# A change to a kernel

A Trainium2 kernel in Tile. Each change is traced through the code before it is run; then its result is given, and at the end why.

## The inputs

From the reference program:

~~~python
D_MODEL = 1024
BATCH = 1
SEQ = 256
DEPTH = 2
HEAD_DIM = 64
A_HEADS = 8
A_KV = 2
B_HEADS = 8
B_KV = 2
C_HEADS = 16
D_FF = 2816
GRID_W = 64
Q_BLOCK = 128
WINDOW = 128
NA_KH = 8
NA_KW = 16
ROPE_THETA = 10000.0
EPS = 1e-6
EVEN_IN = (A_HEADS + 2 * A_KV + B_HEADS + 2 * B_KV) * HEAD_DIM
EVEN_OUT = (A_HEADS + B_HEADS) * HEAD_DIM
ODD_IN = 3 * C_HEADS * HEAD_DIM
ODD_OUT = C_HEADS * HEAD_DIM
NEG_INF = -1e30
kernel_name = "hybrid_axial_window_neighbourhood_encoder"
_drawn_inputs = setup_inputs
def setup_inputs(seed: int = 0) -> dict:
    key = jax.random.key(seed)
    ks = iter(jax.random.split(key, 32))
    f32 = jnp.float32
    n_even = (DEPTH + 1) // 2
    n_odd = DEPTH // 2
    def w(shape, fan_in):
        return jax.random.normal(next(ks), shape, f32) * (fan_in ** -0.5)
    def gain(shape):
        return 1.0 + 0.1 * jax.random.normal(next(ks), shape, f32)
    return {
        "x": jax.random.normal(next(ks), (BATCH, SEQ, D_MODEL), f32),
        "ffn1_norm": gain((DEPTH, D_MODEL)),
        "ffn1_w_gate": w((DEPTH, D_MODEL, D_FF), D_MODEL),
        "ffn1_w_up": w((DEPTH, D_MODEL, D_FF), D_MODEL),
        "ffn1_w_down": w((DEPTH, D_FF, D_MODEL), D_FF),
        "mix_norm": gain((DEPTH, D_MODEL)),
        "ffn2_norm": gain((DEPTH, D_MODEL)),
        "ffn2_w_gate": w((DEPTH, D_MODEL, D_FF), D_MODEL),
        "ffn2_w_up": w((DEPTH, D_MODEL, D_FF), D_MODEL),
        "ffn2_w_down": w((DEPTH, D_FF, D_MODEL), D_FF),
        "even_w_in": w((n_even, D_MODEL, EVEN_IN), D_MODEL),
        "a_q_norm": gain((n_even, HEAD_DIM)),
        "a_k_norm": gain((n_even, HEAD_DIM)),
        "b_sink": 0.5 * jax.random.normal(next(ks), (n_even, B_HEADS), f32),
        "even_w_out": w((n_even, EVEN_OUT, D_MODEL), EVEN_OUT),
        "odd_w_qkv": w((n_odd, D_MODEL, ODD_IN), D_MODEL),
        "c_rel_bias": 0.1 * jax.random.normal(next(ks), (n_odd, C_HEADS, 2 * NA_KH - 1, 2 * NA_KW - 1), f32),
        "odd_w_out": w((n_odd, ODD_OUT, D_MODEL), ODD_OUT),
        "final_norm": gain((D_MODEL,)),
    }
def setup_inputs(seed=0):
    import zlib
    import numpy as np
    out = dict(_drawn_inputs(seed))
    spreads = {}
    factors = {'a_q_norm': 7.02, 'a_k_norm': 7.752, 'b_sink': 42.889, 'c_rel_bias': 3.317}
    for name, (base, spread) in spreads.items():
        noise = np.random.default_rng([zlib.crc32(name.encode()), seed]).standard_normal(out[name].shape)
        drawn = base * np.exp(spread * noise) if base else spread * noise
        out[name] = __import__('jax').numpy.asarray(drawn.astype(out[name].dtype))
    for name, factor in factors.items():
        out[name] = (out[name] * factor).astype(out[name].dtype)
    return out
~~~

## The kernel

This version passes the check below. Parts that the changes do not touch are left out, as marked.

~~~python
from contextlib import ExitStack
from functools import partial
import numpy as np
import concourse.bass as bass
import concourse.tile as tile
from concourse import mybir
F32 = mybir.dt.float32
F32R = mybir.dt.float32r
BF16 = mybir.dt.bfloat16
U16 = mybir.dt.uint16
AF = mybir.ActivationFunctionType
ALU = mybir.AluOpType
AX = mybir.AxisListType
PSUM = bass.MemoryType.PSUM
P = 128
T = 256
NT = 2
D = 1024
KD = D // P
FF = 2816
HD = 64
GRID_W = 64
ROWS = T // GRID_W
EPS = 1e-6
THETA = 10000.0
NEG = -1e30
SCALE = HD ** -0.5
FF_CHUNKS = [512, 512, 512, 512, 512]
FF_MIXED = 256
DOWN = {
# ... lines 31 to 35 left out
FIT = {"wp": 7, "sum": 3}
RAWS = 3
RATE = {0: 0.6, 2: 0.68, 3: 0.51, 5: 0.68}
DOWN_RATE = {0: 1.24, 2: 1.38, 3: 1.32, 5: 1.2}
ENDS = {0: [0.43, 0], 2: [0.4, 1], 3: [0.34, 3], 5: [0.26, 2]}
EVEN_RATE = [0.38, 0.48, 0.48, 0.48, 0.5]
ODD_RATE = [0.51, 0.41, 0.51, 0.49, 0.51, 0.39, 0.49, 0.51]
HELD = 2
X_WAIT = 5
R_WAIT = 3
GLU_WAIT = 6
TURN_WAIT = [1, 16]
SUMS_WAIT = [6, 2]
SILU_WAIT = [3, 4, 2]
NAT_WAIT = 2
ROPE_WAIT = [3, 3]
KB_WAIT = {
# ... lines 53 to 55 left out
KA_WAITS = [[1, 6], [0, 5]]
QA_WAIT = [9, 9]
ROWS, ROWS_WAIT = 4, 30
BIAS_WAIT, BIAS_GAP = 4, [0, 3]
EVEN_GAP = {
# ... lines 61 to 63 left out
ODD_GAP = [[7, 4, 4, 4, 4, 4, 4, 4], [3, 3, 5, 3, 3, 3, 5, 4]]
EVEN_WAITS = {
# ... lines 66 to 68 left out
ODD_WAITS = [
# ... lines 70 to 72 left out
SEVEN = {
# ... lines 74 to 78 left out
AHEAD_RATE = {
# ... lines 80 to 84 left out
SEVEN_RATE = {
# ... lines 86 to 90 left out
SEVEN_WAIT = {
# ... lines 92 to 96 left out
SEVEN_GAP = {
# ... lines 98 to 102 left out
WARM = 6
FILL = [1, 2]
SQ_WAIT = [4, 8]
AHEAD_START = 8
FIRST = [1, 1, 2, 2, 2]
FILLER = 112
HALF = [slice(0, HD), slice(HD, P)]
ROW = 224
BANKS = {"pj": 2, "s": 3, "o": 1, "tp": 2}
ORDERED = {
    mybir.EngineType.PE, mybir.EngineType.Activation, mybir.EngineType.DVE, mybir.EngineType.SP, mybir.EngineType.Pool
}
class Split:
    def __init__(self, raw, uses, last=False, narrow=False, kind="wp", then=None):
        self.raw, self.last, self.narrow, self.kind, self.then = raw, last, narrow, kind, then
        n = raw.shape[1]
        self.left = sum(uses[i % len(uses)] for i in range(n))
        self.parts, self.made = None, 0
    def step(self):
        return 1 if self.narrow else self.raw.shape[1]
class Piece:
    def __init__(self, split, i):
        self.split, self.i, self.w = split, i, split.raw.shape[-1]
def constants():
    f = np.float32
    def angles(pos, dim):
        inv = f(THETA) ** (-np.arange(0, dim, 2, dtype=f) / f(dim))
        a = pos.astype(f)[:, None] * inv[None, :]
        return np.cos(a), np.sin(a)
# ... lines 132 to 158 left out
def pairs(stage):
    return [({"p": "plain", "s": "strassen"}[o[0]], int(o[1:])) for o in DOWN[stage].split()]
class Stage:
    def __init__(self, n):
        self.n, self.hT, self.r = n, [[], []], [None, None]
class Trunk:
    def __init__(self, ctx, tc, a, out):
        self.ctx, self.tc, self.nc, self.a, self.out = ctx, tc, tc.nc, a, out
        pool = lambda name, bufs, **kw: ctx.enter_context(tc.tile_pool(name=name, bufs=bufs, **kw))
# ... lines 168 to 174 left out
        self.rate = RATE[0]
        self.tasks, self.last, self.last_v = [], [], [[], []]
        self.units, self.whole, self.queue, self.due, self.half = self.plan(), [], [], 0, None
        self.live = {kind: 0 for kind in FIT}
        self.ahead = len(FIRST) - RAWS
        self.hts = {}
    def name(self, s):
        self.n += 1
        return f"{s}_{self.n}"
    def bank(self, tag):
        return self.acc.tile([P, 512], F32, tag=tag, name=self.name(tag), bufs=BANKS[tag])
    def t(self, shape, tag, bufs=1, dtype=F32):
        return self.ph.tile(shape, dtype, tag=tag, name=self.name(tag), bufs=bufs)
    def little(self, shape, tag, bufs=1):
        return self.two.tile(shape, F32, tag=tag, name=self.name(tag), bufs=bufs)
    def phase(self, body, *args):
        with self.tc.tile_pool(name=self.name("phase"), bufs=1, reuse_waits="tile") as self.ph:
            body(*args)
    def spawn(self, gen, wait=0):
        task = [wait, gen]
        self.tasks.append(task)
        return task
    def start(self, gen):
        task = self.spawn(gen)
        self.step(task)
        return task
    def step(self, task):
        try:
            task[0] = next(task[1])
        except StopIteration:
            self.tasks.remove(task)
            task[1] = None
    def finish(self, task):
        while task[1] is not None:
            self.tick(False)
    def tick(self, supply=True):
        self.low()
        for task in list(self.tasks):
            task[0] -= 1
            if task[0] <= 0 and task[1] is not None:
                self.step(task)
        if supply:
            self.due += self.rate
            n = self.whole[0].step() if self.whole else 1
            if self.due >= n and self.room():
                self.due = min(self.due - n, n)
                self.supply()
    def room(self):
        if not self.whole:
            return False
        split = self.whole[0]
        return split.made > 0 or self.live[split.kind] < FIT[split.kind]
    def plan(self):
        a = self.a
        def columns(w2d, spans, units=None, kind="narrow"):
            w = sum(n for _, n in spans)
            k = 0
            for nk in units or (4, 4):
                pieces, o = [], 0
                for c0, n in spans:
                    src = w2d[k * P : (k + nk) * P, c0 : c0 + n].rearrange("(k p) n -> p k n", p=P)
                    pieces.append(((slice(0, P), slice(0, nk), slice(o, o + n)), src))
                    o += n
                yield pieces, nk, w, [2], kind
                k += nk
        def ffn(n, l, stage):
            c0 = 0
            for ci, w in enumerate(FF_CHUNKS):
                first = stage == 0 and c0 == 0
                if ci in SEVEN[stage]:
                    for k in range(0, KD, 2):
                        pieces = []
                        for i, name in enumerate(("_w_gate", "_w_up")):
                            src = a[n + name][l][k * P : (k + 2) * P, c0 : c0 + w].rearrange("(k p) n -> p k n", p=P)
                            pieces.append(((slice(0, P), slice(0, 2), slice(i * w, i * w + w)), src))
                        yield pieces, 2, D, [2], "strassen" if k >= KD - 2 * SEVEN[stage][ci] else "wide"
                    c0 += w
                    continue
# ... lines 253 to 255 left out
            for k in range(0, KD, 4):
                pieces = []
                for i, name in enumerate(("_w_gate", "_w_up")):
                    src = a[n + name][l][k * P : (k + 4) * P, c0 : c0 + FF_MIXED].rearrange("(k p) n -> p k n", p=P)
                    pieces.append(((slice(0, P), slice(0, 4), slice(i * FF_MIXED, (i + 1) * FF_MIXED)), src))
                yield pieces, 4, 2 * FF_MIXED, [2], "wide"
            for i, (kind, pair) in enumerate(pairs(stage)):
                src = a[n + "_w_down"][l][2 * pair * P : 2 * (pair + 1) * P, :].rearrange("(k p) n -> p k n", p=P)
                uses = [2, 3 if stage == 5 and i >= len(pairs(stage)) - HELD else 2]
                yield [(slice(0, P), src)], 2, D, uses, "wide" if kind == "plain" else kind
        def even():
            w_in, w_out = a["even_w_in"][0], a["even_w_out"][0]
            for spans in ([(512, 256), (1280, 256)], [(768, 512)], [(0, 512)]):
                yield from columns(w_in, spans)
            for g in (1, 0):
                for nh in range(2):
                    pieces = []
                    for s in range(2):
                        r0 = g * 512 + s * 256
                        src = w_out[r0 : r0 + 256, nh * 512 : nh * 512 + 512].rearrange("(j p) n -> p j n", p=HD)
                        pieces.append((slice(64 * s, 64 * s + 64), src))
                    yield pieces, 4, 512, [2], "narrow"
        def odd():
            w_qkv, w_out = a["odd_w_qkv"][0], a["odd_w_out"][0]
            for g in range(2):
                for i in (1, 0, 2):
                    yield from columns(w_qkv, [(i * D + g * 512, 512)])
            for g in range(2):
                for nh in range(2):
                    src = w_out[g * 512 : g * 512 + 512, nh * 512 : nh * 512 + 512].rearrange("(j p) n -> p j n", p=P)
                    yield [(slice(0, P), src)], 4, 512, [2], "narrow"
# ... lines 287 to 292 left out
    def load(self):
        unit = next(self.units, None)
        if unit is None:
            return
        pieces, nk, w, uses, kind = unit
        if nk * w > 512:
            raw = self.raw.tile([P, nk, w], F32, tag="raw", name=self.name("raw"))
        else:
            raw = self.t([P, nk, w], "raw", 2)
        for sl, src in pieces:
            self.nc.sync.dma_start(raw[sl], src)
        halves = lambda t: t.rearrange("p (a w) -> p a w", a=2)
# ... lines 305 to 309 left out
    def coming(self, splits):
        self.whole += splits
        self.queue += [Piece(split, i) for split in splits for i in range(split.raw.shape[1])]
# ... lines 313 to 317 left out
        def all_sums():
            two = splits[2].raw = self.t([P, 2, 512], "two")
            add(two, second[:, 1:2, :].to_broadcast([P, 2, 512]), halves(flat[:, 512:1536]))
            add(b12, two[:, 1, :], b22)
            add(b11, b12, b21)
# ... lines 323 to 329 left out
    def supply(self):
        self.low()
        if not self.whole:
            return
        split = self.whole[0]
        _, a, w = split.raw.shape
        if split.parts is None:
            if split.kind == "wp":
                split.parts = [self.wp.tile([P, 2, 512], F32R, tag=n, name=self.name(n)) for n in ("hi", "lo")]
# ... lines 339 to 348 left out
    def low(self):
# ... lines 350 to 354 left out
        self.low_part(lo[:, sl], split.raw[:, sl], hi[:, sl])
        if split.then is not None:
            split.then()
            split.then = None
        if split.last and sl.stop == split.raw.shape[1]:
            if self.ahead:
                self.ahead -= 1
            else:
                self.load()
    def take(self, n):
        while len(self.queue) < n:
            self.load()
        got, self.queue = self.queue[:n], self.queue[n:]
        return got
    def mm(self, ps, lh, piece, first, last, sl=slice(None), on=False):
        split = piece.split
        while split.made <= piece.i:
            self.supply()
        if self.half is not None and self.half[0] is split and self.half[1].stop > piece.i:
            self.low()
        (h, l), (wh, wl) = lh, (t[:, piece.i, sl] for t in split.parts)
        mm = partial(self.nc.tensor.matmul, skip_group_check=on)
        mm(ps, h, wh, start=first, stop=False)
        mm(ps, h, wl, start=False, stop=False)
        mm(ps, l, wh, start=False, stop=last)
        split.left -= 1
        self.live[split.kind] -= split.left == 0
        self.tick()
    def high_part(self, hi, src):
        self.nc.scalar.activation(hi, src, AF.Copy)
    def low_part(self, lo, src, hi):
        self.nc.vector.tensor_tensor(lo, src, hi.bitcast(F32), op=ALU.subtract)
    def rstd(self, ss, n, width):
        nc = self.nc
        v = self.two.tile([P, 16], F32, tag="var", name=self.name("var"))
        nc.vector.tensor_scalar(v[:, :n], ss, 1.0 / width, EPS, op0=ALU.mult, op1=ALU.add)
        r = self.two.tile([P, 16], F32, tag=f"rstd{n}", name=self.name("rstd"), bufs=4)
        nc.gpsimd.tensor_tensor(r[:, :n], v[:, :n], self.mhalf[:, :n], op=ALU.pow)
        return r
    def row_rstd(self, tt, dest):
        nc = self.nc
        ss = self.two.tile([P, 2], F32, tag="ss", name=self.name("ss"))
        for i in range(2):
            sq = self.one.tile([P, 512], F32, tag="sq", name=self.name("sq"))
            nc.scalar.activation(sq, self.x[tt][:, i * 512 : i * 512 + 512], AF.Square, accum_out=ss[:, i : i + 1])
            yield 1
        s = self.two.tile([P, 1], F32, tag="s1", name=self.name("s1"))
        nc.vector.tensor_tensor(s, ss[:, 0:1], ss[:, 1:2], op=ALU.add)
        dest[tt] = self.rstd(s, 1, D)[:, 0:1]
    def part_h(self, tb, tt, i, k, j):
        if (i, tt) not in self.hts:
            self.hts[i, tt] = [self.one.tile([P, KD, P], F32R, tag=f"hT{tt}{p}", name=self.name(f"t{p}")) for p in "hl"]
        hi, lo = (t[:, k, :] for t in self.hts[i, tt])
        gain = self.gains[:, i * KD + k : i * KD + k + 1]
        self.nc.scalar.activation(hi, tb[:, j * P : j * P + P], AF.Copy, scale=gain)
        return hi, lo
    def part_l(self, tb, tt, i, k, j, hl):
        gain = self.gains[:, i * KD + k : i * KD + k + 1]
        self.nc.vector.scalar_tensor_tensor(
            hl[1], tb[:, j * P : j * P + P], gain, hl[0].bitcast(F32), op0=ALU.mult, op1=ALU.subtract
        )
    def prepare(self, tt, i, half, dest):
        nc = self.nc
        tb = self.bank("tp")
        for j in range(4):
            b = half * 4 + j
            nc.tensor.transpose(tb[:, j * P : (j + 1) * P], self.x[tt][:, b * P : (b + 1) * P], self.ident)
        yield 1
        his = [self.part_h(tb, tt, i, half * 4 + j, j) for j in range(4)]
        yield 1
        for j, hl in enumerate(his):
            self.part_l(tb, tt, i, half * 4 + j, j, hl)
        dest += his
    def ready(self, tt):
        while len(self.now.hT[tt]) < KD:
            self.tick(False)
        return self.now.hT[tt]
    def rstd_of(self, tt):
        while self.now.r[tt] is None:
            self.tick(False)
        return self.now.r[tt]
    def turned(self, src, n=4):
        tb = self.bank("tp")
        for i in range(n):
            self.nc.tensor.transpose(tb[:, i * P : (i + 1) * P], src[:, i * P : (i + 1) * P], self.ident)
        return tb
    def turned_over(self, m, w):
        two = self.t([P, 512], "turned", 3)
        planes, back = (t.bitcast(U16)[:, : 2 * w] for t in (two, m))
        self.nc.scalar.copy(planes.rearrange("p (h c) -> p h c", h=2), back.rearrange("p (c h) -> p h c", h=2))
        yield TURN_WAIT[0]
        self.nc.sync.dma_start_transpose(back.rearrange("p (j t) -> p j t", t=P), planes)
        yield TURN_WAIT[1]
        self.nc.scalar.copy(planes.rearrange("p (c h) -> p h c", h=2), back.rearrange("p (h c) -> p h c", h=2))
        yield 1
        return two
    def split_psum(self, tb, n, tag, dest):
        hi = self.t([P, n, P], f"{tag}h", 1, F32R)
        lo = self.t([P, n, P], f"{tag}l", 1, F32R)
        flat = lambda t: t.rearrange("p a b -> p (a b)")
        self.high_part(flat(hi), tb[:, : n * P])
        yield 1
        self.low_part(flat(lo), tb[:, : n * P], flat(hi))
        dest += [(hi[:, i, :], lo[:, i, :]) for i in range(n)]
    def stack_q(self, tb, tag, bufs, dest):
        X = [self.t([P, 4 * P], f"{tag}{s}", bufs, F32R) for s in range(2)]
        for s in range(2):
            self.high_part(X[s][HALF[s]], tb[HALF[s]])
        yield 1
        for s in range(2):
            self.low_part(X[s][HALF[1 - s]], tb[HALF[s]], X[s][HALF[s]])
        dest += [[X[s][:, b * P : b * P + P] for s in range(2)] for b in range(4)]
    def stack_k(self, tb, Z, X):
        for s in range(2):
            self.high_part(Z[s][HALF[s]], tb[HALF[s]])
        yield 1
        for s in range(2):
            self.nc.gpsimd.tensor_copy(X[s][HALF[1 - s]], Z[s][HALF[s]].bitcast(F32))
            self.low_part(X[s][HALF[s]], tb[HALF[s]], Z[s][HALF[s]])
    def keys_tiles(self, shape, name, bufs=1):
        Z, X = ([self.t(shape, f"{name}{kind}{s}", bufs, F32R) for s in range(2)] for kind in "zx")
        for s in range(2):
            self.nc.gpsimd.memset(Z[s][HALF[1 - s]].bitcast(F32), 0.0)
        return Z, X
    def project(self, hT, pieces, tag):
        ps = self.bank(tag)
        n = len(pieces)
        for k in range(n):
            self.mm(ps[:, : pieces[k].w], hT[k], pieces[k], k == 0, k == n - 1)
        return ps
    def add_to_x(self, tt, sl, ps, scale, last=True):
        nxt = self.next
        if nxt.n < 6:
            yield 1
        x = self.x[tt][:, sl.start : sl.start + ps.shape[-1]]
        self.nc.vector.scalar_tensor_tensor(x, ps, scale, x, op0=ALU.mult, op1=ALU.add)
        if last:
            self.after(tt, sl, nxt)
    def first_gates(self, W):
        nc, now = self.nc, self.now
        ps = [self.bank("s") for _ in range(NT)]
        turned = []
        def turn(j):
            banks = [self.bank("pj" if j % 2 else "tp") for _ in range(NT)]
            for tt in range(NT):
                if j + tt == 1 and j == 0:
                    self.warm(FILL[0])
                for i in range(2):
                    k = 2 * j + i
                    nc.tensor.transpose(banks[tt][:, i * P : i * P + P], self.x[tt][:, k * P : k * P + P], self.ident)
            return banks
        def parts(j, banks):
            for tt in range(NT):
                now.hT[tt] += [self.part_h(banks[tt], tt, 0, 2 * j + i, i) for i in range(2)]
            for i in range(2):
                self.supply()
                for tt in range(NT):
                    self.part_l(banks[tt], tt, 0, 2 * j + i, i, now.hT[tt][2 * j + i])
                self.low()
        parts(0, turn(0))
        self.warm(FILL[1])
        self.due = -AHEAD_START * RATE[0]
        for tt in range(NT):
            self.spawn(self.row_rstd(tt, now.r), SQ_WAIT[tt])
        for j in range(KD // 2):
            if j + 1 < KD // 2:
                banks = turn(j + 1)
                parts(j + 1, banks)
            for k in (2 * j, 2 * j + 1):
                for tt in range(NT):
                    self.mm(ps[tt], now.hT[tt][k], W[k], k == 0, k == KD - 1)
        return ps
    def ffn(self):
        nc = self.nc
        self.rate = RATE[self.now.n]
        gT = [{}, {}]
        down = pairs(self.now.n)
        tasks = []
        paired = {2 * pair: [] for kind, pair in down if kind == "strassen"}
        sums = {}
        def silu(tt, w, g, s):
            yield 1
            nc.scalar.activation(s[:, :w], g[:, :w], AF.Silu, scale=self.rstd_of(tt))
        def glu(tt, f0, w, u, s):
            yield 1
            m = self.t([P, 512], "glu", 3)
            nc.vector.scalar_tensor_tensor(m[:, :w], u[:, :w], self.now.r[tt], s[:, :w], op0=ALU.mult, op1=ALU.mult)
            self.spawn(transposed(tt, f0, w, m), GLU_WAIT)
        def transposed(tt, f0, w, m):
            n = w // P
            tb = yield from self.turned_over(m, w)
            pairs = [f for f in range(f0, f0 + n) if f in paired and f + 1 < f0 + n]
            parts = []
            for f in pairs:
                yield from quarters(tt, f, tb, f - f0)
            if tt == 1 and f0 + n - 2 in pairs:
                n -= 1
            yield from self.split_psum(tb, n, f"g{tt}_{f0}_", parts)
            for j, part in enumerate(parts):
                gT[tt][f0 + j] = part
            for f in pairs if tt == 1 else []:
                yield from sums_of(f)
        def quarters(tt, f, tb, at):
            block = lambda i: tb[:, (at + i) * P : (at + i + 1) * P]
            if tt == 0:
                paired[f] = self.t([P, 4, P], "quarters")
                nc.scalar.activation(paired[f][:, 0:2, :].rearrange("p a b -> p (a b)"), tb[:, at * P : (at + 2) * P], AF.Copy)
                return
            q = paired[f]
            nc.scalar.activation(q[:, 2, :], block(0), AF.Copy)
            yield 1
            nc.vector.tensor_tensor(
                q[:, 3:1:-1, :], block(1).unsqueeze(1).to_broadcast([P, 2, P]), q[:, 1:3, :], op=ALU.subtract
            )
        def sums_of(f):
            k = paired[f]
            nc.vector.tensor_tensor(k[:, 1, :], k[:, 2, :], k[:, 1, :], op=ALU.subtract)
            nc.vector.tensor_tensor(k[:, 0, :], k[:, 1, :], k[:, 0, :], op=ALU.add)
            yield SUMS_WAIT[0]
            hi, lo = (self.t([P, 4, P], f"k{f}{p}", 1, F32R) for p in "hl")
            self.high_part(hi, k)
            yield SUMS_WAIT[1]
            self.low_part(lo, k, hi)
            sums[f] = [(hi[:, i, :], lo[:, i, :]) for i in (3, 2, 1, 0)]
        K = []
        sevens = SEVEN[self.now.n]
        most = max(sevens.values())
        def x_sums():
            yield SEVEN_WAIT[self.now.n]
            gap = SEVEN_GAP[self.now.n]
            X = []
            for tt in range(NT):
                while len(self.now.hT[tt]) < KD:
                    yield 1
                x = self.t([P, 2, 512], ("shi", "slo")[tt], FIT["sum"], F32R).bitcast(F32)
                X.append(x.rearrange("p a (k t) -> p (a k) t", t=P)[:, : 2 * most, :])
                hi, lo = (t.bitcast(F32)[:, KD - 2 * most :, :] for t in self.hts[self.now.n, tt])
                nc.vector.tensor_tensor(X[tt], hi, lo, op=ALU.add)
# ... lines 593 to 596 left out
            ]:
                nc.vector.tensor_tensor(o, x, y, op=op)
                yield gap
            places = [(f"g0_{sum(FF_CHUNKS[:ci]) // P}_", FF_CHUNKS[ci] // P) for ci in range(max(sevens), len(FF_CHUNKS))]
            places += [(f"k{f}", 4) for f in sorted(paired, reverse=True)]
            for (tag, n), k in zip(places, (k0, k1, k2, k3)):
# ... lines 603 to 605 left out
                self.low_part(lo, k, hi)
                K.append([(hi[:, q, :], lo[:, q, :]) for q in range(most)])
        def seven_gates(f0, w, pairs7):
            while len(K) < 4:
                self.tick(False)
            self.rate = SEVEN_RATE[self.now.n]
            h, M, c = self.now.hT, {}, {}
            op = nc.vector.tensor_tensor
            def copy():
                yield 1
                c["m"] = self.t([P, 512], "glu", 3)
                nc.scalar.activation(c["m"], M["1"], AF.Copy)
            def common():
                yield 1
                while "m" not in c:
                    yield 1
                w = self.t([P, 512], "silu", 2)
                op(w, M["6"], c["m"], op=ALU.add)
                yield 1
                y = self.t([P, 512], "glu", 3)
                op(y, M["5"], w, op=ALU.subtract)
                yield 1
                nc.vector.scalar_tensor_tensor(w, M["7"], -1.0, w, op0=ALU.mult, op1=ALU.add)
                c["y"], c["w"] = y, w
            def first_gate():
                yield 1
                while "m" not in c:
                    yield 1
                s = self.t([P, 512], "silu", 2)
                op(s, M["00"], c["m"], op=ALU.add)
                yield SILU_WAIT[0]
                nc.scalar.activation(s, s, AF.Silu, scale=self.now.r[0])
                c["s"] = s
            def up(tt, o, u, s):
                nc.vector.scalar_tensor_tensor(o, u, self.now.r[tt], s, op0=ALU.mult, op1=ALU.mult)
                self.spawn(transposed(tt, f0, w, o), GLU_WAIT)
                yield 1
            def rest():
                yield 1
                while "s" not in c or "w" not in c:
                    yield 1
                y, z, m = c["y"], c["w"], c["m"]
                op(y, M["01"], y, op=ALU.add)
                yield 1
                tasks.append(self.start(up(0, y, y, c["s"])))
                yield 1
                op(m, M["10"], z, op=ALU.add)
                yield 1
                op(z, M["5"], z, op=ALU.subtract)
                yield 1
                if "11" in M:
                    op(z, M["11"], z, op=ALU.add)
                yield SILU_WAIT[1]
                nc.scalar.activation(m, m, AF.Silu, scale=self.now.r[1])
                yield SILU_WAIT[2]
                tasks.append(self.start(up(1, m, z, m)))
            def product(name, lh, piece, first, last):
                self.mm(M[name], lh, piece, first, last)
            n7 = KD // 2 - pairs7
            M.update((name, self.bank(tag)) for name, tag in [("00", "s"), ("01", "s"), ("10", "s")])
            if n7:
                M["11"] = self.bank("o")
            for q in range(KD // 2):
                k, first, last = 2 * q, q == n7, q == KD // 2 - 1
                if q < n7:
                    pieces = self.take(4)
                    for i in range(2):
                        for n, piece in enumerate(pieces[2 * i : 2 * i + 2]):
                            for tt in range(NT):
                                product(f"{tt}{n}", h[tt][k + i], piece, k + i == 0, tt == n == 1 and i == 1 and q + 1 == n7)
                    continue
                b11, b21, b22, t7, t5, t8, t6 = self.take(7)
                if first:
                    for task in tasks:
                        self.finish(task)
                    M.update((name, self.bank(tag)) for name, tag in [("1", "pj"), ("5", "pj"), ("7", "tp")])
                    M["6"] = self.bank("tp" if n7 else "o")
                j = q - (KD // 2 - most)
                product("1", h[0][k + 1], b11, first, last)
                if last:
                    self.start(copy())
                product("00", h[0][k], b21, q == 0, last)
                if last:
                    tasks.append(self.start(first_gate()))
                product("01", K[0][j], b22, q == 0, last)
                product("7", K[3][j], t7, first, last)
                product("5", K[2][j], t5, first, last)
                product("10", h[1][k], t8, q == 0, last)
                product("6", K[1][j], t6, first, last)
            self.start(common())
            tasks.append(self.start(rest()))
        f0 = 0
        self.spawn(x_sums())
        for ci, w in enumerate(FF_CHUNKS):
            if ci in sevens:
                seven_gates(f0, w, sevens[ci])
                f0 += w // P
                continue
            self.rate = (AHEAD_RATE if ci + 1 in sevens else RATE)[self.now.n]
            tags = ["pj", "s", "s", "pj"] if ci - 1 in sevens else ["s", "s", "pj", "pj"]
            G = self.take(KD)
            S = []
            if self.now.n + ci == 0:
                both = self.first_gates(G)
            for tt in range(NT):
                g = both[tt] if self.now.n + ci == 0 else self.project(self.ready(tt), G, tags[tt])
                S.append(self.t([P, 512], "silu", 2))
                self.start(silu(tt, w, g, S[tt]))
            U = self.take(KD)
            for tt in range(NT):
                u = self.project(self.now.hT[tt], U, tags[NT + tt])
                tasks.append(self.start(glu(tt, f0, w, u, S[tt])))
            f0 += w // P
        w, V = FF_MIXED, self.take(KD)
        for tt in range(NT):
            both = self.project(self.now.hT[tt], V, "s")
            s = self.t([P, 512], "silu", 2)
            self.start(silu(tt, w, both, s))
            tasks.append(self.start(glu(tt, f0, w, both[:, w:], s)))
        W = {}
        parts = [[slice(0, 512), slice(512, 1024)] for _ in range(NT)]
        if self.next.n == 6:
            self.last_gain = self.t([P, D], "last_gain")
            self.nc.sync.dma_start(self.last_gain, self.a["final_norm"].partition_broadcast(P))
            parts[1] = [slice(0, 512), slice(512, 896), slice(896, 1024)]
        Y = [[self.bank(("o", "pj")[i] if tt == 0 else "s") for i in range(2)] for tt in range(NT)]
        begun = set()
        def use(f, tt, sl, last=False, to=None):
            while f not in gT[tt]:
                self.tick(False)
            i = sl.start // 512
            at = slice(sl.start % 512, (sl.stop - 1) % 512 + 1)
            if to is not None:
                self.mm(to, gT[tt][f], W[f][i], f == held[0], last, at)
                return
            self.mm(Y[tt][i][:, at], gT[tt][f], W[f][i], (tt, i) not in begun, last, at)
            begun.add((tt, i))
        M = {}
        def seven(pair, first, last):
            b11, b21, b22, t7, t5, t8, t6 = self.take(7)
            if first:
                for task in tasks:
                    self.finish(task)
                self.rate = DOWN_RATE[self.now.n]
            f = 2 * pair
            while f not in sums:
                self.tick(False)
            def temp(name, tag, lh, piece):
                if first:
                    M[name] = self.bank(tag)
                self.mm(M[name], lh, piece, first, last)
            d3, d1, d2, d4 = sums[f]
            temp("1", "pj", gT[0][f + 1], b11)
            self.mm(Y[0][0], gT[0][f], b21, False, False)
            self.mm(Y[0][1], d4, b22, False, False)
            temp("7", "tp", d3, t7)
            temp("5", "s", d1, t5)
            self.mm(Y[1][0], gT[1][f], t8, False, False)
            temp("6", "tp", d2, t6)
        def combine():
            op = nc.vector.scalar_tensor_tensor
            x = lambda tt, i: self.x[tt][:, i * 512 : i * 512 + 512]
            more = lambda o, y: nc.vector.tensor_tensor(o, o, y, op=ALU.add)
            yield 1
            c = self.t([P, 512], "silu", 2)
            nc.scalar.activation(c, M["1"], AF.Copy, scale=0.5)
            op(x(0, 0), M["1"], 0.5, x(0, 0), op0=ALU.mult, op1=ALU.add)
            yield 1
            v = self.t([P, 512], "silu", 2)
            op(v, M["6"], 0.5, c, op0=ALU.mult, op1=ALU.add)
            yield 1
            w = self.t([P, 512], "glu", 3)
            op(w, M["7"], -0.5, v, op0=ALU.mult, op1=ALU.add)
            yield 1
            y = self.t([P, 512], "silu", 2)
            op(y, M["5"], 0.5, v, op0=ALU.mult, op1=ALU.subtract)
            yield 1
            more(x(0, 1), y)
            z = self.t([P, 512], "glu", 3)
            yield 1
            op(z, M["5"], 0.5, w, op0=ALU.mult, op1=ALU.subtract)
            yield 1
            more(x(1, 0), w)
            yield 1
            more(x(1, 1), z)
        order = [i for i, (kind, _) in enumerate(down) if kind == "strassen"]
        for i, (kind, pair) in enumerate(down[:-HELD]):
            if kind == "strassen":
                seven(pair, i == order[0], i == order[-1])
                if i == order[-1]:
                    self.start(combine())
                    self.rate, self.due = ENDS[self.now.n]
                continue
            for f in (2 * pair, 2 * pair + 1):
# ... lines 800 to 806 left out
        held = [f for _, pair in down[-HELD:] for f in (2 * pair, 2 * pair + 1)]
        for f in held:
            W[f] = self.take(2)
        for tt in range(NT):
            for sl in parts[tt]:
                to = self.bank("tp")[:, : sl.stop - sl.start] if sl.start > 512 else None
                for f in held:
                    use(f, tt, sl, f == held[-1], to)
                self.start(self.add_to_x(tt, sl, Y[tt][sl.start // 512] if to is None else to, 0.5))
    def attend(self, qT, has_q, kT, v, has_v, tag, dest, gap, waits, norm, sink=None, bias=None, scale=None):
        nc = self.nc
        pT, sums, exs = {}, {}, {}
        def pair(tt, b0, s):
# ... lines 820 to 824 left out
            S = self.scores(tt, b0, s, qT(tt), kT, sink is not None)
            yield next(wait)
            src, m, by = self.maxima(S, tt, b0, s, sink, bias, scale)
            if e is not None:
                nc.gpsimd.tensor_tensor(e[:, s, :], sink[:, s * 4 + b0 : s * 4 + b0 + 2], m, op=ALU.add)
            yield next(wait)
            p = self.exps(src, m, by, sums[tt, b0][:, s, :])
            if e is not None:
                nc.scalar.activation(e[:, s, :], e[:, s, :], AF.Exp)
            self.normalise(p, sums[tt, b0][:, s, :], None if e is None else e[:, s, :], norm)
# ... lines 835 to 843 left out
            O = self.bank("o")[:, : 2 * P]
            while not has_v():
                yield 1
            self.weigh(O, b0, v, pT[tt, b0, 0], pT[tt, b0, 1])
            yield next(wait)
            yield from self.split_psum(O, 2, f"{tag}{tt}{b0}", dest[tt])
        for tt in range(NT):
            for b0 in (0, 2):
                for s in range(2):
                    while not has_q(tt, b0):
                        yield 1
                    self.start(pair(tt, b0, s))
                    yield gap[tt * 4 + b0 + s]
        while len(dest[NT - 1]) < 4:
            yield 1
    def weigh(self, O, b0, v, *pT):
        for i in range(2):
            for kc in range(2):
                for s in range(2):
                    self.nc.tensor.matmul(
                        O[64 * s : 64 * s + 64, i * P : i * P + P],
                        v(b0 + i, s, kc),
                        pT[s][:, i, kc, :],
                        start=(kc == 0),
                        stop=(kc == 1),
                    )
    def scores(self, tt, b0, s, qT, kT, masked):
        nc = self.nc
        S = self.bank("s").rearrange("p (h k) -> p h k", h=2)
        for i in range(2):
            q, (kz, kx) = qT[b0 + i][s], kT(b0 + i)
            nc.tensor.matmul(S[:, i, :], q, kz[s], start=True, stop=False)
            nc.tensor.matmul(S[:, i, :], q, kx[s], start=False, stop=not masked)
            if masked:
                far = 1 - tt
                nc.tensor.matmul(S[:, i, far * P : far * P + P], self.ident16, self.far[tt], start=False, stop=True)
        return S
    def maxima(self, S, tt, b0, s, sink, bias, scale):
        nc = self.nc
        m = self.little([P, 2], "m", 6)
        src, by = S, [1.0, 1.0]
        if bias is None:
            nc.vector.tensor_reduce(m, S, axis=AX.X, op=ALU.max, negate=True)
        else:
            grid = lambda t: t.rearrange("p (m k) -> p m k", k=GRID_W)
            src = self.t([P, 2, T], "p", 4)
            for i in range(2):
                nc.vector.tensor_tensor_reduce(
                    grid(src[:, i, :]), grid(S[:, i, :]), bias(tt, b0 + i, s), 1.0, NEG, ALU.add, ALU.max, m[:, i : i + 1]
                )
            mm = m
            m = self.little([P, 2], "m2", 6)
            nc.vector.tensor_scalar(m, mm, -1.0, None, op0=ALU.mult)
        if scale is not None:
            by = scale(tt, b0, s)
            mm = m
            m = self.little([P, 2], "m2", 6)
            nc.vector.tensor_tensor(m, mm, by, op=ALU.mult)
            by = [by[:, i : i + 1] for i in range(2)]
        if sink is not None:
            sk = sink[:, s * 4 + b0 : s * 4 + b0 + 2]
            mm = m
            m = self.little([P, 2], "m2", 6)
            nc.vector.scalar_tensor_tensor(m, sk, -1.0, mm, op0=ALU.mult, op1=ALU.min)
        return src, m, by
    def exps(self, src, m, by, sums):
        nc = self.nc
        p = self.t([P, 2, T], "p", 4) if src.space == PSUM else src
        for i in range(2):
            nc.scalar.activation(
                p[:, i, :], src[:, i, :], AF.Exp, bias=m[:, i : i + 1], scale=by[i], accum_out=sums[:, i : i + 1]
            )
        return p
    def normalise(self, p, sums, e, eng):
        nc = self.nc
        if e is not None:
            tot = self.little([P, 2], "tot", 6)
            nc.vector.tensor_tensor(tot, sums, e, op=ALU.add)
            sums = tot
        r = self.little([P, 2], "r", 6)
        nc.vector.reciprocal(r, sums)
        for i in range(2):
            eng.tensor_scalar(p[:, i, :], p[:, i, :], r[:, i : i + 1], 1.0, op0=ALU.mult, op1=ALU.mult)
    def transposed(self, p):
        nc = self.nc
        tb = self.bank("tp")
        for i in range(2):
            for kc in range(2):
                o = (i * 2 + kc) * P
                nc.tensor.transpose(tb[:, o : o + P], p[:, i, kc * P : kc * P + P], self.ident)
        return tb
    def rope(self, eng, dst, x, heads, axial, C, S, r=None):
# ... lines 936 to 938 left out
        def times(o, i, t):
            if r is None:
                eng.tensor_tensor(o, i, t, op=ALU.mult)
            else:
                eng.scalar_tensor_tensor(o, i, r, t, op0=ALU.mult, op1=ALU.mult)
# ... lines 944 to 956 left out
    def squares(self, x, n, r):
        sq = self.t([P, n, HD], f"sq{n}", 2)
        flat = lambda t: t.rearrange("p a b -> p (a b)")
        self.nc.scalar.activation(flat(sq), flat(x), AF.Square, scale=r)
        return sq
    def head_rstd(self, sq, n):
        ss = self.little([P, n], f"ssq{n}", 2)
        self.nc.vector.tensor_reduce(ss, sq, axis=AX.X, op=ALU.add)
        return self.rstd(ss, n, HD)[:, :n]
    def even(self, sink):
# ... lines 967 to 978 left out
        by = [None, None]
        made = {"a": [], "b": []}
        def keys(g, tt, ps):
# ... lines 982 to 995 left out
            yield KB_WAIT[g][tt]
            tb = self.bank("tp")
            nc.tensor.transpose(tb[:, :P], flat(kr), self.ident)
            yield 1
# ... lines 1000 to 1019 left out
        def heads(g):
            return self.attend(
                lambda tt: qT[g][tt],
                lambda tt, b0: len(made[g]) > 2 + tt and all(task[1] is None for task in made[g][: 3 + tt]),
                lambda b: kT[g],
                lambda b, s, kc: vv[g][kc][:, s * HD : s * HD + HD],
# ... lines 1026 to 1033 left out
            )
        def both():
            yield from heads("b")
            yield from heads("a")
        self.rate = next(rates)
        W = self.take(KD)
        for tt in range(NT):
            ps = self.project(self.ready(tt), W, "s")
            for g in "ba":
                made[g].append(self.start(keys(g, tt, ps)))
        attention = None
        for g in "ba":
            self.rate = next(rates)
            W = self.take(KD)
            for tt in range(NT):
                ps = self.project(self.now.hT[tt], W, "pj")
                made[g].append(self.start(queries(g, tt, ps)))
                if attention is None:
                    attention = self.start(both())
        self.out_proj([oT["b"], oT["a"]], attention, rates)
    def out_proj(self, oT, attention, rates):
        for g in range(2):
            self.rate = next(rates)
            W = self.take(8)
            for tt in range(NT):
                ps = [self.bank("pj") for _ in range(2)]
                for half in range(2):
                    while len(oT[g][tt]) < 2 * half + 2:
                        self.tick(False)
                    for nh in range(2):
                        for k in (2 * half, 2 * half + 1):
                            self.mm(ps[nh], oT[g][tt][k], W[nh * 4 + k], k == 0, k == 3)
                        if half == 1:
                            sl = slice(nh * 512, nh * 512 + 512)
                            self.start(self.add_to_x(tt, sl, ps[nh], 1.0, g == 1))
        self.finish(attention)
    def fetch_row(self, rel, n):
        row = self.row_pool.tile([P, 2, ROW], F32, tag="rows", name=self.name("rows"), bufs=ROWS)
        for j in range(2):
            off = 2 * n * 465 + (5 - j) * 31 - 48
            src = bass.AP(rel.tensor, rel.offset + off, [[1, 64], [465, 2], [1, 5 * 31 + 64]])
            self.nc.sync.dma_start(row[64 * j : 64 * j + 64, :, 0 : 5 * 31 + 64], src)
        self.rows.append(row)
    def first_rows(self, rel):
        for n in range(ROWS):
            yield ROWS_WAIT
            self.fetch_row(rel, n)
    def bias_tables(self, rel, tables, read):
        nc = self.nc
        yield BIAS_WAIT
        for n in range(8):
            while n >= 5 and read[n - 5] < 4 or n == 4 and read[1] < 2:
                yield 1
            bias = self.t([P, 2, 6, GRID_W], "bias", 5)
            for i in range(2):
# ... lines 1089 to 1092 left out
                if i == 0:
                    yield BIAS_GAP[n // 4]
            tables.append(bias)
            if n + ROWS < 8:
                self.fetch_row(rel, n + ROWS)
            yield BIAS_GAP[n // 4]
    def odd(self, rel):
# ... lines 1100 to 1105 left out
        def bias(g, tt, b, s):
            read[4 * g + b] += 1
            return tables[4 * g + b][:, s, 2 - 2 * tt : 6 - 2 * tt, ::-1]
        def natural(i, tt, ps, dst):
            yield 1
            r = self.rstd_of(tt)
            if i == 0 and rs[tt] is None:
                rs[tt] = self.little([P, 1], f"rs{tt}")
                nc.vector.tensor_scalar(rs[tt], r, SCALE, None, op0=ALU.mult)
# ... lines 1115 to 1125 left out
        def values(tt, ps, vv):
            yield 1
            v = self.t([P, 512], f"ov{tt}", 2)
            nc.scalar.activation(v, ps, AF.Copy, scale=self.now.r[tt])
            vv.append(v)
        def heads(g, qT, kT, vv):
            return self.attend(
                lambda tt: qT[tt],
                lambda tt, b0: (
                    len(made[g]) > 2 + tt
                    and all(task[1] is None for task in made[g][: 3 + tt])
                    and len(tables) > 4 * g + b0 + 1
                ),
                lambda b: [[t[:, b, :] for t in tiles] for tiles in kT],
                lambda b, s, kc: vv[kc][:, (2 * b + s) * HD : (2 * b + s + 1) * HD],
                lambda: len(vv) == NT,
                f"ot{g}_",
                oT[g],
# ... lines 1144 to 1147 left out
            )
        def both():
            yield from groups[0]
            while len(groups) == 1:
                yield 1
            yield from groups[1]
        for g in range(2):
# ... lines 1155 to 1157 left out
            for i in (1, 0, 2):
                self.rate = next(rates)
                W = self.take(KD)
                for tt in range(NT):
                    ps = self.project(self.ready(tt), W, "pj")
                    if i == 2:
                        self.start(values(tt, ps, vv))
                        continue
                    dst = qT[tt] if i == 0 else kT
                    made[g].append(self.start(natural(i, tt, ps, dst)))
                if i == 0:
                    groups.append(heads(g, qT, kT, vv))
                    if g == 0:
                        attention = self.start(both())
        self.out_proj(oT, attention, rates)
    def after(self, tt, sl, nxt):
        nc = self.nc
        if nxt.n < 6:
            half = sl.start // 512
            self.spawn(self.prepare(tt, nxt.n, half, nxt.hT[tt]), X_WAIT)
            if half == 1:
                self.spawn(self.row_rstd(tt, nxt.r), R_WAIT)
# ... lines 1180 to 1184 left out
        v = self.two.tile([P, 1], F32, tag="last_v", name=self.name("v"), bufs=6)
        if (tt, h) in ((0, 1), (1, 0)):
            nc.scalar.activation(sq, x[:, sl], AF.Square, scale=D ** -0.5, accum_out=v)
        else:
            so_far = self.last_v[1][-1] if tt else EPS
            if tt and sl.start == 512:
                nc.vector.tensor_scalar(so_far, so_far, EPS, None, op0=ALU.add)
            nc.vector.tensor_tensor_reduce(sq[:, :w], x[:, sl], x[:, sl], 1.0 / D, so_far, ALU.mult, ALU.add, v)
        self.last_v[tt].append(v)
        if not tt:
            nc.gpsimd.tensor_tensor(self.last[0][:, half], x[:, half], gain[:, half], op=ALU.mult)
        elif not h:
            a, b = self.last_v[0]
            nc.vector.tensor_scalar(a, b, a, None, op0=ALU.add)
# ... lines 1199 to 1205 left out
    def last_r(self, v):
        r = self.two.tile([P, 1], F32, tag="last_r", name=self.name("r"))
        self.nc.gpsimd.tensor_tensor(r, v, self.mhalf[:, 0:1], op=ALU.pow)
        return r
    def rows_out(self, tt, r, scaled):
        y = self.last[tt]
        self.nc.scalar.activation(y[:, scaled], y[:, scaled], AF.Copy, scale=r)
        out = self.out.rearrange("b s d -> (b s) d")[tt * P : tt * P + P, :]
        for queue, part in ((self.nc.sync, slice(512, D)), (self.nc.scalar, slice(0, 512))):
            queue.dma_start(out[:, part], y[:, part])
    def next_stage(self):
        self.now, self.next = self.next, Stage(self.next.n + 1)
    def tables(self):
        nc = self.nc
        yield 30
        self.tab = self.even_pool.tile([P, NT, 6, HD], F32, tag="tab", name="tab")
        nc.sync.dma_start(self.tab, self.a["c_tab"].rearrange("p (t i d) -> p t i d", t=NT, i=6))
        m16 = self.even_pool.tile([P, 4 * P], BF16, tag="m16", name="m16")
        nc.gpsimd.tensor_copy(m16[:, 0:P], self.ident)
        far = self.even_pool.tile([P, 2 * P], F32, tag="far", name="far")
# ... lines 1226 to 1231 left out
        gq = self.even_pool.tile([P, 2, HD], F32, tag="gq", name="gq")
        nc.sync.dma_start(gq[:, 0, :], self.a["a_q_norm"][0].partition_broadcast(P))
        nc.sync.dma_start(gq[:, 1, :], self.a["a_k_norm"][0].partition_broadcast(P))
        self.gtab = self.even_pool.tile([P, NT, 4, HD], F32, tag="gtab", name="gtab")
        nc.gpsimd.tensor_scalar(gq[:, 0, :], gq[:, 0, :], SCALE, 1.0, op0=ALU.mult, op1=ALU.mult)
        for tt in range(NT):
# ... lines 1238 to 1247 left out
    def run(self):
        nc, a, one = self.nc, self.a, self.one
        zeros = one.tile([P, 512], F32, tag="sq", name="zeros")
        nc.vector.memset(zeros, 0.0)
        zero16 = zeros.bitcast(BF16)[:, 0:512]
        nothing = self.bank("o")
        def warm(n):
            for _ in range(n):
                nc.tensor.matmul(nothing, zero16[:, :P], zero16, start=True, stop=True)
# ... lines 1257 to 1260 left out
        mats = self.mats = one.tile([P, 2 * P], F32, tag="mats", name="mats")
# ... lines 1262 to 1264 left out
        self.x = [one.tile([P, D], F32, tag=f"x{tt}", name=f"x{tt}") for tt in range(NT)]
        xin = a["x"].rearrange("b s d -> (b s) d")
        def load_x(queue, c0, c1):
            for tt in range(NT):
                queue.dma_start(self.x[tt][:, c0:c1], xin[tt * P : tt * P + P, c0:c1])
        self.next = Stage(0)
        def first():
# ... lines 1272 to 1274 left out
            nc.scalar.activation(warm, zeros[:, 0:1], AF.Silu)
            for n in range(len(FIRST)):
                if n == 1:
                    load_x(nc.sync, 256, 512)
# ... lines 1279 to 1284 left out
        with self.tc.tile_pool(name="tables", bufs=1, reuse_waits="tile") as self.even_pool:
# ... lines 1286 to 1291 left out
        with self.tc.tile_pool(name="rows", bufs=1, reuse_waits="tile") as self.row_pool:
# ... lines 1293 to 1299 left out
_INS = [
# ... lines 1301 to 1304 left out
def kernel(**inputs):
# ... lines 1306 to 1314 left out
    for n, v in {**given, **fixed}.items():
        arrays[f"in_{n}"] = v
        args[n] = nc.dram_tensor(f"in_{n}", v.shape, mybir.dt.from_np(v.dtype), kind="ExternalInput").ap()
    out = nc.dram_tensor("out_0", (1, T, D), F32, kind="ExternalOutput").ap()
# ... lines 1319 to 1324 left out
~~~

## The check

Each version is built for the chip and then run in the instruction-level simulator with its race detector on. The run must end, and the outputs must be finite and agree with the reference within bounds. A version can fail by a data race, a semaphore race, a deadlock, NaN or inf, wrong values, a read of memory that it has not written, or a refusal by the build. The simulator fills memory that was never written with NaN and refuses most reads of bytes that still belong to an earlier tile. Tile gives a tile its slot at its first write; tiles of one tag take their slots in the order in which the code first writes them, while other ready work may be reordered; a deadlock over slots is found when the kernel is built.

## Change 1, to the kernel above

~~~diff
--- before.py
+++ after.py
@@ -482,6 +482,13 @@
         for k in range(n):
             self.mm(ps[:, : pieces[k].w], hT[k], pieces[k], k == 0, k == n - 1)
         return ps
+    def project_both(self, pieces, tags):
+        ps = [self.bank(tag) for tag in tags]
+        n = len(pieces)
+        for k in range(n):
+            for tt in range(NT):
+                self.mm(ps[tt], self.now.hT[tt][k], pieces[k], k == 0, k == n - 1)
+        return ps
     def add_to_x(self, tt, sl, ps, scale, last=True):
         nxt = self.next
         if nxt.n < 6:
@@ -707,13 +714,18 @@
             S = []
             if self.now.n + ci == 0:
                 both = self.first_gates(G)
+            if ci:
+                both = self.project_both(G, tags[:NT])
             for tt in range(NT):
-                g = both[tt] if self.now.n + ci == 0 else self.project(self.ready(tt), G, tags[tt])
+                g = both[tt] if self.now.n + ci == 0 or ci else self.project(self.ready(tt), G, tags[tt])
                 S.append(self.t([P, 512], "silu", 2))
                 self.start(silu(tt, w, g, S[tt]))
             U = self.take(KD)
+            last = ci + 1 == len(FF_CHUNKS)
+            if not last:
+                both = self.project_both(U, tags[NT:])
             for tt in range(NT):
-                u = self.project(self.now.hT[tt], U, tags[NT + tt])
+                u = self.project(self.now.hT[tt], U, tags[NT + tt]) if last else both[tt]
                 tasks.append(self.start(glu(tt, f0, w, u, S[tt])))
             f0 += w // P
         w, V = FF_MIXED, self.take(KD)
~~~

### Trace

1. The diff, hunk by hunk.
 - `project_both` is new. It takes two accumulator banks through `self.bank(tag)` ([P, 512] F32, one PSUM bank each) and, for each k, issues `mm` for tt=0 and then tt=1.
 - In `ffn`, gates of each ordinary chunk with `ci > 0` come from `project_both(G, tags[:NT])`. Chunk 0 keeps `first_gates` or `project`.
 - The selection of `g` becomes `both[tt]` for `ci` nonzero.
 - Up projections of every ordinary chunk but index 4 use `project_both(U, tags[NT:])`. Chunk 4 and the mixed chunk stay tile by tile.
 - No new tag, shape or pool appears, so no space sum changes.

2. Does `hT` exist where `ready` is gone? If chunk 0 is ordinary in stage 0, `first_gates` appends eight parts for each tt. In the other stages `self.project(self.ready(tt), ...)` runs for both tt before U. If chunk 0 is a seven chunk, `while len(K) < 4` depends on `x_sums`, which contains `while len(self.now.hT[tt]) < KD`. Hence `hT[tt][0..7]` is filled before any `project_both`.

3. Names. At n=0, ci=0, `both` comes from `first_gates`; it is overwritten after both silu tasks have received `g` as an argument. At n>0, ci=0, `g` comes from `project`. At ci=4, `both` holds the gates and `u` comes from `project`. The new `last` is not the `last` of `seven_gates`, `use` or `seven`: each has its own local or parameter.

4. Accumulation. First trip k=0: tt0 has `start=True`, then two products; tt1 has the same in another bank. Middle k=4: all six have `start=False`. Last k=7: `stop=last` on `l*wh` for each tile. Two groups are now open at once. The Trainium skill's PSUM page says the first matmul clears bits over its own 2 KiB bank only; two live `bank` tiles are separate banks, so neither clears the other's bits. Each bank still gets 24 products in the same k order, so the sums are unchanged.

5. PSUM slots. Ordinary tags are s,s then pj,pj; the limits are s=3, pj=2. Call chunk start tick 0. Gates occupy ticks 1-16; both silu tasks issue on tick 17, during U's first `mm`. U ends at 32, and both glu reads issue at tick 33, the next chunk's tick 1. The next pj write comes 16 ticks into that chunk, so neither pj bank is reused before its reader is issued. The next gates use s banks whose silu reads were issued at 17.

6. After a seven chunk the tags are pj,s,s,pj. Could starting the second bank earlier meet an unread product? The pj gate takes M["1"]'s slot; its ACT copy and DVE read issue around the last product round and in the `combine`-free `seven_gates` path only `copy` reads it. The s gate takes M["00"], read by `first_gate` one tick after its product. U starts at 16. `rest` reads M["01"] near tick 3, M["10"] near 5 and M["5"] near 6. The pj bank of U1 is wanted at 16 rather than 24, still after 6. If a seven chunk follows instead, its third s tile is first written on the third `mm`, while glu0, which may hold an s bank, is issued on the first tick.

7. The `silu` tag has 2 slots. Seven's `s` is last read by `up(0)` near tick 4 and `z` by `up(1)` near 13. S0 and S1 are now both first written at 17, after both. In an ordinary sequence both are read at 33 and rewritten at 49.

8. The `glu` tag has 3 slots. A tile written at t is turned at t+6, DMA-transposed at t+7 and last read at t+23. The new pairs come at 33,33 and 65,65; the fourth at 65 is past 56. After a seven chunk, y runs 4 to 27 and m 13 to 36; the pair at 33 takes the free slot and y's. Before a seven chunk, the pair written at its tick 1 is last read at 24, while `y` in `common` comes after at least 28 product ticks. In chunk 4, U stays staggered: writes at 25, 33, then mixed 41 and 49. The 25 tile ends at 48, just before 49; the untouched `last` branch keeps that order.

9. `turned`, 3 slots: ordinary pairs start at 39,39 and are finished with near 59; the next start at 71. After a seven chunk, y's starts near 10 and is done by about 33, m's starts near 19, so the pair at 39 has a free slot and y's.

10. Lockstep `transposed`: does tt1 read `paired[f]` before tt0 sets it? Tasks are stepped in list order; glu 0 is started first, so its `transposed` is spawned first. Both reach `quarters` on one tick; tt0 assigns the tile and issues its ACT copy without yielding, then tt1 runs. Tile orders the DVE subtract behind that write.

11. `quarters` has one slot. tt1's chain is at 25, DVE 26, sums 27, `high_part` 33, `low_part` 35 of the following chunk. The next tt0 `quarters` moves from 49 to 57, further behind 35. After a seven chunk tt1's sums end near 47, again before 57. tt1's timing is not moved.

12. The two crossbar transposes now issue in adjacent steps, both from `nc.sync`. The Trainium skill's DMA page restricts transposes on different streams; this is one stream. Each works on its own m and planes tile, and Tile waits on completion for the later ACT read.

13. Weight slots. Per split `left` still counts two uses per piece; both happen. Release of a two-piece split moves from `mm` 10,12,14,16 to 4,8,12,16. In `project_both` a forced `supply` happens only after earlier pieces are fully used, so it stays below seven live `wp` splits. Could earlier release let strassen splits take `shi`/`slo` slots while `x_sums` holds one of three? That needs supply to be gated by `room()` and to run through the remaining wide pieces first. SEVEN, its waits, `load`, `strassen` and parts of `x_sums` are left out, so this point cannot be closed. The printed lines show no cycle.

14. Forecast: the closest new access is the concurrent pair of `glu` tiles after a seven chunk, closed by y's last read at 27 against writes at 33. tt1's `paired[f]` read is closed by task order. The residue is the altered weight-supply timing, a possible slot deadlock with no printed line that establishes it. A pass is expected.

Correction to step 6: M["1"] is read only by the ACT `copy`; there is no DVE read, and it is issued on the next product's tick.

Verdict before the run: it passes the check (chance of passing: 84 in 100).

### Result

The version passed the check. It also gave the right result on a Trainium2 chip.

## Why change 1 passed

A near version deadlocked:

~~~text
DeadlockException: Deadlock detected!
Tile glu_279_1273 (needed by I-1274, InstTensorScalarPtr from kernel.py::548) is waiting for a slot of tag 'glu' of pool 'phase_3' (bufs=3); all of that tag's slots are held by glu_257_1180, glu_258_1182, glu_278_1270.
If the tiles on a line above must be live at the same time, raise bufs= for their tag or give some of them another tag.
  line 1328, in kernel: with tile.TileContext(nc, schedule_with_timeline_sim=True) as tc, ExitStack() as ctx:
~~~

From that version to this one:

~~~diff
--- before.py
+++ after.py
@@ -715,5 +715,5 @@
             if self.now.n + ci == 0:
                 both = self.first_gates(G)
-            if self.now.n + ci and ci:
+            if ci:
                 both = self.project_both(G, tags[:NT])
             for tt in range(NT):
@@ -722,14 +722,17 @@
                 self.start(silu(tt, w, g, S[tt]))
             U = self.take(KD)
-            both = self.project_both(U, tags[NT:])
+            last = ci + 1 == len(FF_CHUNKS)
+            if not last:
+                both = self.project_both(U, tags[NT:])
             for tt in range(NT):
-                tasks.append(self.start(glu(tt, f0, w, both[tt], S[tt])))
+                u = self.project(self.now.hT[tt], U, tags[NT + tt]) if last else both[tt]
+                tasks.append(self.start(glu(tt, f0, w, u, S[tt])))
             f0 += w // P
         w, V = FF_MIXED, self.take(KD)
-        both = self.project_both(V, ["s", "s"])
         for tt in range(NT):
+            both = self.project(self.now.hT[tt], V, "s")
             s = self.t([P, 512], "silu", 2)
-            self.start(silu(tt, w, both[tt], s))
-            tasks.append(self.start(glu(tt, f0, w, both[tt][:, w:], s)))
+            self.start(silu(tt, w, both, s))
+            tasks.append(self.start(glu(tt, f0, w, both[:, w:], s)))
         W = {}
         parts = [[slice(0, 512), slice(512, 1024)] for _ in range(NT)]
~~~

The easiest place to break was the `glu` tag, which has three slots. A tile written at tick t is copied at t+6, transposed back into itself at t+7 and read for the last time at t+23. These waits come from `GLU_WAIT` and `TURN_WAIT`.

Two full ordinary chunks are 32 ticks apart, so a pair written at 33 is last read at 56, before the next pair at 65. Chunk 4 is followed by the mixed chunk, which has only 16 products. Counted from chunk 4's start, the near version's `project_both(U, tags[NT:])` and `project_both(V, ["s", "s"])` put writes at 33, 33, 49 and 49. The first slot frees only at 56, so four tiles are needed at once.

The message agrees: `glu_257_1180`, `glu_258_1182` and `glu_278_1270` hold every slot while `glu_279_1273` waits. Only the lines for chunk 4's U and for V change behaviour between this version and the one that passed, so they are chunk 4's pair and the mixed pair. The blocking read is emitted after the waiting write, and the build found a cycle.

Here `last = ci + 1 == len(FF_CHUNKS)` and the per-tile `project` of V give 25, 33, 41 and 49. The first tile's last read is emitted at 48, one tick before the fourth write. The deciding rule, that a slot frees only after its tile's last access, comes from the message together with the code's order. The guard edit `if ci:` changes nothing.

The trace in hindsight. Step 8 decided it: "The 25 tile ends at 48, just before 49". Step 6 is false in "wanted at 16 rather than 24": where U comes from `project_both`, U1's first product follows 16 gate products and one U0 product, so 17 ticks; its M["5"] read near 6 still precedes it. Its "DVE read" of M["1"] is false too, and the trace corrected that itself. Step 5's count is sound, but step 6's "first written on the third `mm`" holds only where `n7` is nonzero; with `n7` zero, the third `s` tile is first written by the sixth product. Step 8's "y runs 4 to 27 and m 13 to 36" starts both too late: `common` first writes y at tick 2, and `copy` first writes m during the seven chunk's last round. The last reads at 27 and 36 stand, and so does the conclusion. Step 11's move "from 49 to 57" does not hold where the next chunk is chunk 4: its tt0 write stays at 25, so its `quarters` stays at 49, still after 35 and 47. Steps 6 and 8 lean on `SEVEN`, whose values are left out. Step 13 rested on left-out supply lines; the pass settles that open slot doubt for this build.

To carry over. When products of two tiles are interleaved so that their results arrive together, count how many tiles of each slot-limited tag are live until their last emitted read, especially where a full chunk is followed by a shorter one.
